# Forgetting-attention logits: the decay moves from two extra contraction rows, and the causal mask from a VectorE add, into a precomputed bias, with heads packed in pairs and a new attention order

A Trainium2 kernel in Tile, reviewed for correctness before it was run.

## The reference

~~~python
import jax, jax.numpy as jnp
from jax import lax
import numpy as np
D_MODEL = 1024
BATCH = 1
SEQ = 256
DEPTH = 2
N_A_LAYERS = DEPTH // 2
N_B_LAYERS = DEPTH - N_A_LAYERS
D_FF = 2816
D_RNN = 1344
N_LRU_BLOCKS = 16
LRU_BLOCK = D_RNN // N_LRU_BLOCKS
CONV_WIDTH = 4
LRU_C = 8.0
N_HEADS = 16
HEAD_DIM = 64
D_ATTN = N_HEADS * HEAD_DIM
Q_BLOCK = 128
EPS = 1e-6
kernel_name = "yoco_rglru_forgetting_attention_macaron"
def rms_norm(x, g):
    xf = x.astype(jnp.float32)
    y = xf * lax.rsqrt(jnp.mean(xf * xf, axis=-1, keepdims=True) + EPS)
    return (y * g.astype(jnp.float32)).astype(x.dtype)
def swiglu(x, w_gate, w_up, w_down):
    return (jax.nn.silu(x @ w_gate) * (x @ w_up)) @ w_down
def causal_depthwise_conv(x, w, b):
    S = x.shape[1]
    xp = jnp.pad(x, ((0, 0), (CONV_WIDTH - 1, 0), (0, 0)))
    y = b
    for k in range(CONV_WIDTH):
        y = y + xp[:, k:k + S] * w[k]
    return y
def rg_lru(x, w_a, b_a, w_x, b_x, lam):
    Bn, S, _ = x.shape
    xb = x.reshape(Bn, S, N_LRU_BLOCKS, LRU_BLOCK)
    r = jax.nn.sigmoid(jnp.einsum('bsnc,ncd->bsnd', xb, w_a).reshape(Bn, S, D_RNN) + b_a)
    i = jax.nn.sigmoid(jnp.einsum('bsnc,ncd->bsnd', xb, w_x).reshape(Bn, S, D_RNN) + b_x)
    log_a = -LRU_C * r.astype(jnp.float32) * jax.nn.softplus(-lam.astype(jnp.float32))
    a = jnp.exp(log_a)
    u = jnp.sqrt(-jnp.expm1(2.0 * log_a)) * (i * x).astype(jnp.float32)
    def combine(c1, c2):
        a1, b1 = c1
        a2, b2 = c2
        return a1 * a2, a2 * b1 + b2
    _, h = lax.associative_scan(combine, (a, u), axis=1)
    return h.astype(x.dtype)
def recurrent_block(x, w_in, conv_w, conv_b, w_a, b_a, w_x, b_x, lam, w_out):
    gx = x @ w_in
    gate, rec = gx[..., :D_RNN], gx[..., D_RNN:]
    rec = causal_depthwise_conv(rec, conv_w, conv_b)
    rec = rg_lru(rec, w_a, b_a, w_x, b_x, lam)
    return (jax.nn.gelu(gate) * rec) @ w_out
def shared_kv(h, g, w_kv, w_f, b_f):
    Bn, S, _ = h.shape
    hn = rms_norm(h, g)
    kv = (hn @ w_kv).reshape(Bn, S, 2, N_HEADS, HEAD_DIM)
    k = kv[:, :, 0].transpose(0, 2, 1, 3)
    v = kv[:, :, 1].transpose(0, 2, 1, 3)
    log_f = jax.nn.log_sigmoid((hn @ w_f + b_f).astype(jnp.float32))
    c = jnp.cumsum(log_f, axis=1).transpose(0, 2, 1)
    return k, v, c
def forgetting_attention(xq, w_q, w_o, k, v, c):
    Bn, S, _ = xq.shape
    q = (xq @ w_q).reshape(Bn, S, N_HEADS, HEAD_DIM).transpose(0, 2, 1, 3) * (HEAD_DIM ** -0.5)
    outs = []
    for blk in range(S // Q_BLOCK):
        q0 = blk * Q_BLOCK
        end = q0 + Q_BLOCK
        logits = jnp.einsum('bhqd,bhkd->bhqk', q[:, :, q0:end], k[:, :, :end]).astype(jnp.float32)
        logits = logits + c[:, :, q0:end, None] - c[:, :, None, :end]
        qpos = q0 + jnp.arange(Q_BLOCK)
        kpos = jnp.arange(end)
        logits = jnp.where(kpos[None, :] <= qpos[:, None], logits, -jnp.inf)
        p = jax.nn.softmax(logits, axis=-1).astype(v.dtype)
        outs.append(jnp.einsum('bhqk,bhkd->bhqd', p, v[:, :, :end]))
    o = jnp.concatenate(outs, axis=2).transpose(0, 2, 1, 3).reshape(Bn, S, D_ATTN)
    return o @ w_o
def setup_inputs(seed: int = 0) -> dict:
    key = jax.random.key(seed)
    ks = iter(jax.random.split(key, 40))
    f32 = jnp.float32
    def nrm(shape, fan_in):
        return jax.random.normal(next(ks), shape, f32) * (fan_in ** -0.5)
    def gain(shape):
        return 1.0 + 0.05 * jax.random.normal(next(ks), shape, f32)
    def small(shape):
        return 0.02 * jax.random.normal(next(ks), shape, f32)
    L, NA, NB = DEPTH, N_A_LAYERS, N_B_LAYERS
    x = jax.random.normal(next(ks), (BATCH, SEQ, D_MODEL), f32)
    u = jax.random.uniform(next(ks), (NA, D_RNN), f32, minval=0.9, maxval=0.999)
    a0 = u ** (1.0 / LRU_C)
    rg_lambda = jnp.log(a0) - jnp.log1p(-a0)
    return {
        "x": x,
        "ffn1_pre_g": gain((L, D_MODEL)),
        "ffn1_w_gate": nrm((L, D_MODEL, D_FF), D_MODEL),
        "ffn1_w_up": nrm((L, D_MODEL, D_FF), D_MODEL),
        "ffn1_w_down": nrm((L, D_FF, D_MODEL), D_FF),
        "ffn1_post_g": gain((L, D_MODEL)),
        "mix_pre_g": gain((L, D_MODEL)),
        "mix_post_g": gain((L, D_MODEL)),
        "ffn2_pre_g": gain((L, D_MODEL)),
        "ffn2_w_gate": nrm((L, D_MODEL, D_FF), D_MODEL),
        "ffn2_w_up": nrm((L, D_MODEL, D_FF), D_MODEL),
        "ffn2_w_down": nrm((L, D_FF, D_MODEL), D_FF),
        "ffn2_post_g": gain((L, D_MODEL)),
        "rg_w_in": nrm((NA, D_MODEL, 2 * D_RNN), D_MODEL),
        "rg_conv_w": nrm((NA, CONV_WIDTH, D_RNN), CONV_WIDTH),
        "rg_conv_b": small((NA, D_RNN)),
        "rg_w_a": nrm((NA, N_LRU_BLOCKS, LRU_BLOCK, LRU_BLOCK), LRU_BLOCK),
        "rg_b_a": small((NA, D_RNN)),
        "rg_w_x": nrm((NA, N_LRU_BLOCKS, LRU_BLOCK, LRU_BLOCK), LRU_BLOCK),
        "rg_b_x": small((NA, D_RNN)),
        "rg_lambda": rg_lambda,
        "rg_w_out": nrm((NA, D_RNN, D_MODEL), D_RNN),
        "kv_norm_g": gain((D_MODEL,)),
        "w_kv": nrm((D_MODEL, 2 * D_ATTN), D_MODEL),
        "w_fgate": nrm((D_MODEL, N_HEADS), D_MODEL),
        "b_fgate": jax.random.uniform(next(ks), (N_HEADS,), f32, minval=1.0, maxval=4.0),
        "attn_w_q": nrm((NB, D_MODEL, D_ATTN), D_MODEL),
        "attn_w_o": nrm((NB, D_ATTN, D_MODEL), D_ATTN),
    }
def reference(x, ffn1_pre_g, ffn1_w_gate, ffn1_w_up, ffn1_w_down, ffn1_post_g,
              mix_pre_g, mix_post_g,
              ffn2_pre_g, ffn2_w_gate, ffn2_w_up, ffn2_w_down, ffn2_post_g,
              rg_w_in, rg_conv_w, rg_conv_b, rg_w_a, rg_b_a, rg_w_x, rg_b_x, rg_lambda, rg_w_out,
              kv_norm_g, w_kv, w_fgate, b_fgate, attn_w_q, attn_w_o):
    h = x
    k = v = c = None
    for layer in range(DEPTH):
        if layer == N_A_LAYERS:
            k, v, c = shared_kv(h, kv_norm_g, w_kv, w_fgate, b_fgate)
        f = swiglu(rms_norm(h, ffn1_pre_g[layer]), ffn1_w_gate[layer], ffn1_w_up[layer], ffn1_w_down[layer])
        h = h + 0.5 * rms_norm(f, ffn1_post_g[layer])
        hn = rms_norm(h, mix_pre_g[layer])
        if layer < N_A_LAYERS:
            j = layer
            m = recurrent_block(hn, rg_w_in[j], rg_conv_w[j], rg_conv_b[j], rg_w_a[j], rg_b_a[j],
                                rg_w_x[j], rg_b_x[j], rg_lambda[j], rg_w_out[j])
        else:
            j = layer - N_A_LAYERS
            m = forgetting_attention(hn, attn_w_q[j], attn_w_o[j], k, v, c)
        h = h + rms_norm(m, mix_post_g[layer])
        f = swiglu(rms_norm(h, ffn2_pre_g[layer]), ffn2_w_gate[layer], ffn2_w_up[layer], ffn2_w_down[layer])
        h = h + 0.5 * rms_norm(f, ffn2_post_g[layer])
    return h
_drawn_inputs = setup_inputs
def setup_inputs(seed=0):
    import zlib
    import numpy as np
    out = dict(_drawn_inputs(seed))
    spreads = {}
    factors = {'rg_b_a': 8.0, 'rg_b_x': 8.0}
    for name, (base, spread) in spreads.items():
        noise = np.random.default_rng([zlib.crc32(name.encode()), seed]).standard_normal(out[name].shape)
        drawn = base * np.exp(spread * noise) if base else spread * noise
        out[name] = __import__('jax').numpy.asarray(drawn.astype(out[name].dtype))
    for name, factor in factors.items():
        out[name] = (out[name] * factor).astype(out[name].dtype)
    return out
~~~

## The kernel before

This version passed the check below.

Parts that the change does not touch are left out, as marked.

~~~python
import math
from contextlib import ExitStack
import concourse.bass as bass
import concourse.tile as tile
from concourse import mybir
from concourse.masks import make_identity
from concourse._compat import with_exitstack
F32 = mybir.dt.float32
F32R = mybir.dt.float32r
BF16 = mybir.dt.bfloat16
AF = mybir.ActivationFunctionType
ALU = mybir.AluOpType
AX = mybir.AxisListType
P = 128
D = 1024
S = 256
DFF = 2816
DRNN = 1344
BLK = 84
RT = 126
NRT = 11
NH = 16
HD = 64
HA = HD + 2
EPS = 1e-6
RAW = 5
WB = 9
HT = 5
LAG = 7
MID = 4
NEG = -1e30
LOAD = 1.9
LATE = 4.0
SHARE = 0.8
def width(i):
    return RT if i < 10 else BLK
@with_exitstack
def trunk_kernel(ctx: ExitStack, tc: tile.TileContext, A: dict, out: bass.AP):
    nc = tc.nc
    ctx.enter_context(nc.allow_non_contiguous_dma(reason="small blocks of the gate weights"))
    ctx.enter_context(tc.manual_schedule(engines={mybir.EngineType.PE}))
    cpool = ctx.enter_context(tc.tile_pool(name="const", bufs=1))
    wpool = ctx.enter_context(tc.tile_pool(name="w", bufs=1))
    hpool = ctx.enter_context(tc.tile_pool(name="h", bufs=1))
    spool = ctx.enter_context(tc.tile_pool(name="small", bufs=4))
    psum = ctx.enter_context(tc.tile_pool(name="psum", bufs=1, space=bass.MemoryType.PSUM))
    uid = [0]
    def nm(s):
        uid[0] += 1
        return f"{s}_{uid[0]}"
    def mmbank():
        return psum.tile([P, 512], F32, tag="mm", name=nm("mm"), bufs=4)
    def gtbank():
        return psum.tile([P, 512], F32, tag="gt", name=nm("gt"), bufs=2)
    def trbank():
        return psum.tile([P, 512], F32, tag="tr", name=nm("tr"), bufs=2)
    pace = {"t": 7.0}
    def tensor_work(n):
        pace["t"] += n * 0.445e-3
    pend = []
    queue = []
    purse = [0.0]
    def defer(n, fn):
        pend.append([n, fn])
    def tick():
        for p in list(pend):
            p[0] -= 1
            if p[0] < 0:
                pend.remove(p)
                p[1]()
        purse[0] = min(purse[0] + SHARE, SHARE)
        if state["p"] >= OPEN:
            prepare_next()
        while queue and purse[0] > 0:
            cost, _, fn = queue.pop(0)
            purse[0] -= cost
            fn()
    def flush(key):
        n = max([i for i, q in enumerate(queue) if q[1] == key], default=-1)
        with tc.high_priority():
            for _ in range(n + 1):
                queue.pop(0)[2]()
    h = [hpool.tile([P, D], F32, tag=f"h{t}", name=f"h{t}") for t in range(2)]
    def load_h(t, a, b, q=nc.sync):
        q.dma_start(h[t][:, a * P:b * P], A["x"][0, t * P:(t + 1) * P, a * P:b * P])
    grow0 = spool.tile([P, 512], F32, tag="junk", name="grow0", bufs=1)[:16, :P]
    nc.scalar.dma_start(grow0, A["ffn1_pre_g"].rearrange("l (k p) -> (l k) p", p=P))
    ident = cpool.tile([P, P], F32, name="ident")
    make_identity(nc, ident)
    identr = cpool.tile([P, P], F32R, name="identr")
    nc.vector.tensor_copy(identr, ident)
    mhalf = cpool.tile([P, 1], F32, name="mhalf")
    nc.gpsimd.memset(mhalf, -0.5)
    warm = cpool.tile([P, 1], F32, name="warm")
    nc.scalar.activation(warm, mhalf, AF.Silu)
    def keep_busy(n):
        ps = trbank()
        for _ in range(n):
            nc.tensor.matmul(ps, nc.const_aps.tensor(1.0, (P, P), BF16), nc.const_aps.tensor(1.0, (P, 512), BF16),
                             start=True, stop=True)
    gT = cpool.tile([P, 56], F32, name="gT")
    def gains_T(rows, n, c):
        tp = trbank()
        nc.tensor.transpose(tp[:, :n], rows, ident[:n, :n])
        nc.vector.tensor_scalar(gT[:, c:c + n], tp[:, :n], 32.0, None, ALU.mult)
    GI = {("ffn1", 0): 0, ("ffn1", 1): 8, ("mix", 0): 16, ("mix", 1): 24,
          ("ffn2", 0): 32, ("ffn2", 1): 40, "kv": 48}
    xhi = hpool.tile([P, 8, S], F32R, name="xhi")
    xlo = hpool.tile([P, 8, S], F32R, name="xlo")
# ... lines 110 to 115 left out
    def new_raw():
        return wpool.tile([P, 1024], F32, tag="raw", name=nm("raw"), bufs=RAW)
    def load_raw(src, parts, n, pieces=1):
        v = new_raw()[:parts, :n]
        if len(src.shape) == 3:
            a, m = src.shape[1] // pieces, n // pieces
            for c in range(pieces):
                nc.sync.dma_start(v[:, c * m:(c + 1) * m].rearrange("p (a b) -> p a b", a=a),
                                  src[:, c * a:(c + 1) * a, :])
        else:
            nc.sync.dma_start(v, src)
        return v
    def split(rawv, parts, n, pieces=1, pin=False):
        u = Unit()
        hi = wpool.tile([P, 1024], F32R, tag="whi", name=nm("whi"), bufs=WB)
        lo = wpool.tile([P, 1024], F32R, tag="wlo", name=nm("wlo"), bufs=WB)
        m = n // pieces
        for c in range(0, n, m):
            up = nc.scalar.activation(hi[:parts, c:c + m], rawv[:, c:c + m], AF.Copy)
            if settled[0] or pin:
                tc.keep_in_program_order(up)
                settled[0] = False
            nc.vector.tensor_tensor(lo[:parts, c:c + m], rawv[:, c:c + m], hi[:parts, c:c + m].bitcast(F32), ALU.subtract)
        u.hi, u.lo = hi[:parts, :n], lo[:parts, :n]
        return u
    def mm3(ps, xh, xl, wh, wl, first, last):
        tensor_work(3 * wh.shape[1])
        nc.tensor.matmul(ps, xh, wh, start=first, stop=False)
        nc.tensor.matmul(ps, xh, wl, start=False, stop=False)
        nc.tensor.matmul(ps, xl, wh, start=False, stop=last)
    def mm3w(ps, wh, wl, xh, xl, first, last):
        tensor_work(3 * xh.shape[1])
        nc.tensor.matmul(ps, wh, xh, start=first, stop=False)
        nc.tensor.matmul(ps, wh, xl, start=False, stop=False)
        nc.tensor.matmul(ps, wl, xh, start=False, stop=last)
    def rstd_of(ss, n, f=1.0, add=nc.gpsimd):
        v = spool.tile([P, 1], F32, tag="nv", name=nm("nv"))
        add.tensor_scalar(v, ss[:, 0:1], ss[:, 1:2] if n == 2 else 0.0, D * EPS * f * f, ALU.add, ALU.add)
        r = spool.tile([P, 1], F32, tag="rstd", name=nm("rstd"), bufs=8)
        nc.gpsimd.tensor_tensor(r, v, mhalf, ALU.pow)
        return r
    def square_sum(src, acc, f=1.0):
        junk = spool.tile([P, D], BF16, tag="junk", name=nm("junk"), bufs=1)
        nc.scalar.activation(junk[:, :src.shape[1]], src, AF.Square, scale=f, accum_out=acc)
    def new_ss():
        return spool.tile([P, 2], F32, tag="ss", name=nm("ss"))
    def to_tp(src, n):
        tp = gtbank()
        for j in range(4):
            nc.tensor.transpose(tp[:, j * P:(j + 1) * P], src[:, n * 512 + j * P:n * 512 + (j + 1) * P], ident)
        return tp
    def x_upper(tp, dest, n):
        gi, xh, xl = dest
        xg = hpool.tile([P, 4, P], F32, tag="t1", name=nm("xg"), bufs=2)
        g = gT[:, gi + 4 * n:gi + 4 * n + 4].unsqueeze(2).to_broadcast([P, 4, P])
        nc.vector.tensor_tensor(xg, tp.rearrange("p (a b) -> p a b", a=4), g, ALU.mult)
        nc.scalar.activation(xh[:, 4 * n:4 * n + 4, :], xg, AF.Copy)
        return xg
    def x_lower(xg, dest, n):
        gi, xh, xl = dest
        nc.vector.tensor_tensor(xl[:, 4 * n:4 * n + 4, :], xg, xh[:, 4 * n:4 * n + 4, :].bitcast(F32), ALU.subtract)
    def to_x(tps, dest):
        with tc.high_priority():
# ... lines 179 to 181 left out
    def to_x_tiles(tps, dest):
# ... lines 183 to 185 left out
        with tc.high_priority():
            for k in range(8):
                src, g = operands(k)
                nc.scalar.activation(xh[:, k, :], src, AF.Copy, scale=g)
            for k in range(8):
                src, g = operands(k)
                nc.vector.scalar_tensor_tensor(xl[:, k, :], src, g, xh[:, k, :].bitcast(F32), ALU.mult, ALU.subtract)
    rs = [None, None]
    settled = [False]
    def stat(t):
        ss = new_ss()
        square_sum(h[t], ss[:, 0:1])
        rs[t] = rstd_of(ss, 1)
    def enter(t, dests, pf, gb, half, last=False, normed=False, wait=3):
# ... lines 200 to 206 left out
        for n in range(2):
            if n == 1 and last:
                r = rstd_of(ss, 2, f, nc.vector)
            t1.append(hpool.tile([P, 512], F32, tag="t1", name=nm("t1"), bufs=2))
# ... lines 211 to 237 left out
        def normed_x():
# ... lines 239 to 243 left out
            for n in range(2):
                hn.append(hpool.tile([P, 512], F32, tag="t1", name=nm("hn"), bufs=2))
# ... lines 246 to 258 left out
        else:
            defer(wait, inputs)
    def gain_bcast(src):
        gb = hpool.tile([P, D], F32, tag="gb", name=nm("gb"), bufs=1)
# ... lines 263 to 268 left out
    OPEN = 4
# ... lines 270 to 273 left out
    near = 3
    def prepare_next(must=False):
        i = state["p"]
        if i >= len(items) or i >= WB and done.get(i - WB, 0) < 2:
# ... lines 278 to 298 left out
    def run(n, lag_in=LAG, lag_out=LAG):
        s = state["a"]
        while state["b"] < n:
# ... lines 302 to 308 left out
            else:
                slot(1, b)
                state["b"] += 1
    def proj_items(w, c0, nn, get_x, post, nk=8):
        kper = min(1024 // nn, 4)
        acc = {}
# ... lines 315 to 336 left out
    def pair_items(wa, wb, c0, nn, get_x, post):
        acc = {}
        for k0 in range(0, 8, 2):
# ... lines 340 to 353 left out
            items.append((prep, work))
    def row_items(w, widths, get_x, post, rows=2, rows0=2, late=False):
        acc = {}
        kept = [[], []]
        nk = len(widths)
        r0 = 0
        for k, kp in enumerate(widths):
# ... lines 361 to 379 left out
            r0 += kp
    def ahead(i, fn):
        prep, work = items[i]
        def both():
# ... lines 384 to 386 left out
    def ffn_items(pool_of, wg, wu, wd, post_g, next_dests, last=False, normed=False):
# ... lines 388 to 390 left out
        def hid_tiles(t):
            if t not in hid:
                hid[t] = (pool_of().tile([P, 22, P], F32R, tag=f"hhi{t}", name=nm("hhi"), bufs=1),
                          pool_of().tile([P, 22, P], F32R, tag=f"hlo{t}", name=nm("hlo"), bufs=1))
            return hid[t]
        def post_gate(c0, nn):
            def f(t, ps):
                s = pool_of().tile([P, 512], F32, tag="sil", name=nm("sil"), bufs=2)
# ... lines 399 to 401 left out
        def post_up(c0, nn):
            alone = nn < 512
            made = []
            def f(t, ps):
                hh, hl = hid_tiles(t)
                s = sil[t][:, :nn]
                pr = pool_of().tile([P, 512], F32, tag="prod", name=nm("prod"), bufs=2)
                nc.vector.scalar_tensor_tensor(pr[:, :nn], ps, rs[t][:, 0:1], s, ALU.mult, ALU.mult)
                if alone:
                    moved = pool_of().tile([P, 512], F32R, tag="sil", name=nm("prr"), bufs=2)
                else:
                    moved = hpool.tile([P, 512], F32R, tag="t1", name=nm("prr"), bufs=2)
# ... lines 414 to 448 left out
    def open_pool(key, name):
        cm = tc.tile_pool(name=name, bufs=1, reuse_waits="tile")
        pools[key] = cm.__enter__()
        return cm
    def other_gains():
        grow = spool.tile([P, 512], F32, tag="junk", name="grow", bufs=1)[:40, :P]
# ... lines 455 to 458 left out
    def log1p_into(dst, e, pool, shape, tag):
        d = pool.tile(shape, F32, name=nm(tag))
        s = pool.tile(shape, F32, name=nm(tag))
        q = pool.tile(shape, F32, name=nm(tag))
        w = pool.tile(shape, F32, name=nm(tag))
# ... lines 464 to 472 left out
    rw_cm = tc.tile_pool(name="rgw", bufs=1)
    rw = rw_cm.__enter__()
    NP = 8 * NRT
    prow = rw.tile([NP, RT], F32, name="prow")
    par = rw.tile([RT, NP], F32, name="par")
    hb = rw.tile([RT, 2 * NRT], F32, name="hb")
    la = rw.tile([RT, NRT], F32, name="la")
    ex = rw.tile([RT, NRT], F32, name="ex")
    sp = rw.tile([RT, NRT], F32, name="sp")
    sp2 = rw.tile([RT, NRT], F32, name="sp2")
    sp4 = rw.tile([RT, NRT], F32, name="sp4")
# ... lines 484 to 509 left out
    GCOLS = [(0, 512), (512, 512), (1024, DRNN - 1024)]
# ... lines 511 to 517 left out
    def add_gate_unit(g, k0, kn):
# ... lines 519 to 521 left out
        def work(t, u):
# ... lines 523 to 528 left out
            if k0 + kn == 8:
                if t not in toks:
                    toks[t] = pools["r"].tile([P, DRNN], F32, name=f"tok{t}")
# ... lines 532 to 569 left out
    def conv(p, ps):
# ... lines 571 to 573 left out
        xc = pools["r"].tile([RT, 2, S], F32, tag="xc", name=nm("xc"), bufs=4)
# ... lines 575 to 586 left out
    def gw_unit(p):
# ... lines 588 to 591 left out
        def prep():
            v = box["w"] = rw.tile([P, 1024], F32, tag="gy", name=nm("gw"), bufs=6)[:w, :2 * m * n]
            nc.gpsimd.memset(v, 0.0)
            for g, name in enumerate(("rg_w_a", "rg_w_x")):
                src = A[name][0]
                o = g * m * n
# ... lines 598 to 604 left out
        def work():
            wv, xc = box["w"], xcs[p]
            flush(("c", p))
            if p >= 3:
                flush(("y", (p - 3) // 2))
            ps = [gtbank() for _ in range(m)]
            def gate(g, j, k, rows, start, stop):
                o = g * m * n + k * n + j * RT
                nc.tensor.matmul(ps[j][:w, g * S:(g + 1) * S], wv[rows, o:o + w], xc[rows, k, :], start=start, stop=stop,
                                 skip_group_check=True)
            for g in range(2):
                for j in range(m):
                    gate(g, j, j, slice(0, w), g == 0, m == 1)
            tick()
            if m == 2:
                for g in range(2):
                    gate(g, 0, 1, slice(0, 64), False, True)
                    gate(g, 1, 0, slice(64, w), False, True)
            th[p] = [pools["r"].tile([RT, 2, S], F32, tag=f"th{g}", name=nm("th"), bufs=3) for g in range(2)]
            for g in range(2):
                for j, i in enumerate(tl):
                    nc.scalar.activation(th[p][g][:w, j, :], ps[j][:w, g * S:(g + 1) * S], AF.Tanh, scale=0.5,
                                         bias=hb[:w, g * NRT + i:g * NRT + i + 1])
            after_gates(p)
            tick()
        ahead(20 + 6 * p, prep)
        gw[p] = work
    def after_gates(p):
        tl, w = tiles_of(p), pw(p)
        m = len(tl)
        z, b, xc = th[p][0][:w, :m, :], th[p][1][:w, :m, :], xcs[p][:w, :m, :]
        box = {}
        def zz():
            if p % 2 == 0:
                tt[p // 2] = pools["r"].tile([RT, 4, S], F32, tag="tt", name=nm("tt"), bufs=3)
            t_ = box["t"] = tt[p // 2][:, 2 * (p % 2):2 * (p % 2) + 2, :]
            for (dst, f, c) in ((t_, AF.Tanh, sp2), (th[p][0], AF.Exp, sp4)):
                for j, i in enumerate(tl):
                    nc.scalar.activation(dst[:w, j, :], th[p][0][:w, j, :], f, bias=c[:w, i:i + 1], scale=c[:w, i:i + 1])
            nc.vector.scalar_tensor_tensor(xc, b, 1.0, xc, ALU.add, ALU.mult)
        def newton():
            nc.vector.tensor_scalar(z, z, 0.5, 0.5, ALU.mult, ALU.add)
            nc.vector.scalar_tensor_tensor(b, box["t"][:w, :m, :], 1.0, z, ALU.add, ALU.mult)
        def newton2():
            nc.vector.scalar_tensor_tensor(b, b, 2.0, z, ALU.subtract, ALU.mult)
            nc.vector.tensor_scalar(z, b, -2.0, -1.0, ALU.mult, ALU.add)
        s = m / 2
        queue.extend([(0.7 * s, ("n", p), zz), (1.0 * s, ("n", p), newton), (1.0 * s, ("n", p), newton2)])
        if p % 2 == 1:
            batch(p // 2)
    def batch(g):
        pairs = [p for p in (2 * g, 2 * g + 1)]
        tps, ys = {}, {}
        def roots():
# ... lines 659 to 661 left out
            while plain:
                v = plain.pop(0)
                tc.keep_in_program_order(nc.scalar.activation(v, v, AF.Gelu_apprx_tanh))
        def u_of(p):
            w, m = pw(p), len(tiles_of(p))
# ... lines 667 to 669 left out
        def scan(p, j):
            w = pw(p)
            v = tt[g][:w, 2 * (p % 2) + j, :]
            nc.vector.tensor_tensor_scan(v, th[p][0][:w, j, :], v, 0.0, ALU.mult, ALU.add)
        def gate_T(t):
            tok = toks[t][:, 4 * g * RT:]
            tp = tps[t] = trbank()
            for j in range(len(pairs) * 2 if g < 2 else 3):
                w = width(4 * g + j)
                nc.tensor.transpose(tp[:w, j * P:(j + 1) * P], tok[:, j * RT:j * RT + w], ident)
        def product(t):
            y = ys[t] = pools["r"].tile([RT, 4, P], F32, tag="y", name=nm("y"), bufs=2)
            if t == 0:
                yy[g] = [rw.tile([P, 1024], F32R, tag="gy", name=nm("y"), bufs=6).rearrange("p (t a b) -> p t a b", t=2, a=4)
                         for _ in range(2)]
            for (a, b, w) in parts_of(g):
                tp = tps[t][:w, a * P:b * P].rearrange("p (a b) -> p a b", a=b - a)
                nc.vector.tensor_tensor(y[:w, a:b, :], tp, tt[g][:w, a:b, t * P:(t + 1) * P], ALU.mult)
                nc.scalar.activation(yy[g][0][:w, t, a:b, :], y[:w, a:b, :], AF.Copy)
        def low(t):
            yh, yl = yy[g]
            for (a, b, w) in parts_of(g):
                nc.vector.tensor_tensor(yl[:w, t, a:b, :], ys[t][:w, a:b, :], yh[:w, t, a:b, :].bitcast(F32), ALU.subtract)
        key = ("y", g)
        q = [(0.0, key, roots)]
        for p in pairs:
            s = len(tiles_of(p)) / 2
            q.append((1.3 * s, key, lambda p=p: u_of(p)))
            q += [(0.72, key, lambda p=p, j=j: scan(p, j)) for j in range(len(tiles_of(p)))]
        q.append((0.0, key, lambda: (gate_T(0), gate_T(1))))
        for t in range(2):
            q.append((0.7, key, lambda t=t: product(t)))
        for t in range(2):
            q.append((0.7, key, lambda t=t: low(t)))
        queue.extend(q)
    def parts_of(g):
        return [(0, 4, RT)] if g < 2 else [(0, 2, RT), (2, 3, BLK)]
    for g in range(2):
        for k0 in range(0, 8, 2):
# ... lines 709 to 711 left out
    for k0 in (0, 3, 6):
        add_gate_unit(2, k0, min(3, 8 - k0))
    add_rec_units(4)
    add_rec_units(5)
# ... lines 716 to 718 left out
    RG_ORDER = ("0g0 0g1 0g2 0g3 0g4 0g5 0g6 0g7 1g0 1g1 r0 1g2 r1 gw0 1g3 1g4 r2 gw1 1g5 1g6 r3 gw2 1g7 "
                "0g8 0g9 0g10 r4 gw3 r5 1g8 gw4 1g9 1g10 gw5").split()
    OUT_ORDER = [0] * 8 + [1] * 6 + [0] * 3 + [1] * 5
# ... lines 722 to 730 left out
    row_items(A["rg_w_out"][0], [width(i) for i in range(NRT)], get_yy,
              lambda t, accs: enter(t, [main_dest(GI[("ffn2", 0)], t)], accs, gbox["mix0"], False))
    ahead(n_rg, load_gb("mix0", A["mix_post_g"][0]))
    n_wout = len(items)
    kv = {}
    zx = [None, None]
    def dests_l1(t):
        zx[t] = (pools["f"].tile([P, 22, P], F32R, tag=f"hhi{t}", name=nm("zhi"), bufs=1),
                 pools["f"].tile([P, 22, P], F32R, tag=f"hlo{t}", name=nm("zlo"), bufs=1))
        return [main_dest(GI[("ffn1", 1)], t), (GI["kv"], zx[t][0][:, :8, :], zx[t][1][:, :8, :])]
    ffn_items(lambda: pools["f"], A["ffn2_w_gate"][0], A["ffn2_w_up"][0], A["ffn2_w_down"][0], A["ffn2_post_g"][0], dests_l1)
    n_ffn2 = len(items)
    def kv_tiles():
        lp = ctx.enter_context(tc.tile_pool(name="kv", bufs=1, reuse_waits="tile"))
        kv["kT"] = lp.tile([HA, NH, S], F32, name="kT")
        kv["v"] = [lp.tile([P, D], F32, name=f"v{t}") for t in range(2)]
        kv["lf"] = [lp.tile([P, NH + 8], F32, name=f"lf{t}")[:, :NH] for t in range(2)]
        kv["c"] = [lp.tile([NH, P], F32, name=f"c{t}") for t in range(2)]
        kv["bfb"] = lp.tile([P, NH], F32, name="bfb")
        for n in ("triu", "mone", "cmask"):
            kv[n] = lp.tile([P, P], F32, name=n)
    def kv_constants():
        keep = tc.keep_in_program_order
        triu, cm = kv["triu"], kv["cmask"]
        keep(nc.gpsimd.dma_start(kv["bfb"], A["b_fgate"].partition_broadcast(P)))
        keep(nc.gpsimd.memset(triu, -1.0))
        keep(nc.gpsimd.affine_select(out=triu, in_=triu, compare_op=ALU.is_ge, fill=0.0, base=0,
                                     pattern=[[1, P]], channel_multiplier=-1))
        keep(nc.gpsimd.memset(kv["mone"], -1.0))
        keep(nc.gpsimd.memset(cm, 0.0))
        keep(nc.gpsimd.affine_select(out=cm, in_=cm, compare_op=ALU.is_ge, fill=NEG, base=0,
                                     pattern=[[-1, P]], channel_multiplier=1))
        keep(nc.gpsimd.memset(kv["kT"][HD:HA, :, :], 1.0))
    def att_rows():
        tc.keep_in_program_order(nc.scalar.activation(warm, mhalf, AF.Exp))
        for t in range(2):
            tc.keep_in_program_order(nc.gpsimd.dma_start(att["q"][t][HD:HD + 1, :, :], kv["c"][t]))
            tc.keep_in_program_order(nc.gpsimd.dma_start(att["q"][t][HD + 1:HA, :, :], kv["mone"][:NH, :]))
    def heads_T(pool, ps, t, n, scale, dst):
        tok = pool.tile([P, 512], F32, tag="prod", name=nm("htok"), bufs=2)
        with tc.high_priority():
            nc.vector.tensor_scalar(tok, ps, rs[t][:, 0:1], scale, ALU.mult, ALU.mult)
        def turn():
            tp = trbank()
            for j in range(4):
                nc.tensor.transpose(tp[:, j * P:(j + 1) * P], tok[:, j * P:(j + 1) * P], ident)
            to = dst[:HD, 8 * n:8 * n + 8, :].rearrange("p (a two) b -> p a two b", two=2)
            with tc.high_priority():
                nc.scalar.activation(to[:, :, 0, :], tp[:HD, :].rearrange("p (a b) -> p a b", a=4), AF.Copy)
                nc.vector.tensor_copy(to[:, :, 1, :], tp[HD:, :].rearrange("p (a b) -> p a b", a=4))
        defer(2, turn)
    def post_k(n):
        return lambda t, ps: heads_T(pools["f"], ps, t, n, 1.0, kv["kT"][:, :, t * P:(t + 1) * P])
    def post_f(t, ps):
        fp = pools["f"]
        z = fp.tile([P, NH], F32, tag="z", name=nm("z"), bufs=2)
        az = fp.tile([P, NH], F32, tag="az", name=nm("az"), bufs=2)
        lp = fp.tile([P, NH], F32, tag="lp", name=nm("lp"), bufs=2)
        nc.vector.scalar_tensor_tensor(z, ps, rs[t][:, 0:1], kv["bfb"], ALU.mult, ALU.add)
        nc.scalar.activation(az, z, AF.Abs)
        nc.scalar.activation(az, az, AF.Tanh, scale=0.5)
        def rest():
            log1p_into(lp, az, fp, [P, NH], "l1")
            nc.vector.tensor_scalar(lp, lp, math.log(2.0), None, ALU.subtract)
            nc.vector.tensor_scalar(z, z, 0.0, -1.0, ALU.min, ALU.mult)
            nc.vector.tensor_tensor(kv["lf"][t], z, lp, ALU.subtract)
            defer(15, lambda: running(t))
        rest()
    def running(t):
        pc = gtbank()
        if t == 1:
            nc.tensor.matmul(pc[:NH, :P], kv["lf"][0], kv["mone"], start=True, stop=False)
        nc.tensor.matmul(pc[:NH, :P], kv["lf"][t], kv["triu"], start=t == 0, stop=True)
        nc.vector.tensor_copy(kv["c"][t], pc[:NH, :P])
        nc.gpsimd.dma_start(kv["kT"][HD + 1:HA, :, t * P:(t + 1) * P], kv["c"][t])
    def z_x(t, k):
        return zx[t][0][:, k, :], zx[t][1][:, k, :]
    VCOLS = [(0, 344), (344, 340), (684, 340)]
    def v_items(c0, n, extra):
        nn = n + extra
        acc = {}
        for k0 in range(0, 8, 2):
            def prep(k0=k0):
                raw = new_raw()
                v = raw[:, :2 * nn].rearrange("p (k n) -> p k n", k=2)
                rows = slice(k0 * P, (k0 + 2) * P)
                nc.sync.dma_start(v[:, :, :n], A["w_kv"][rows, D + c0:D + c0 + n].rearrange("(k p) n -> p k n", p=P))
                if extra:
                    nc.sync.dma_start(v[:, :, n:], A["w_fgate"][rows, :].rearrange("(k p) n -> p k n", p=P))
                return split(raw[:, :2 * nn], P, 2 * nn)
            def work(t, u, k0=k0):
# ... lines 822 to 827 left out
                if k0 == 6:
                    if extra:
                        post_f(t, ps[:, n:])
                    nc.scalar.activation(kv["v"][t][:, c0:c0 + n], ps[:, :n], AF.Copy, scale=rs[t][:, 0:1])
            items.append((prep, work))
    for i, (c0, n) in enumerate(VCOLS):
        v_items(c0, n, NH if i == 0 else 0)
    for n in range(2):
        proj_items(A["w_kv"], n * 512, 512, z_x, post_k(n))
    n_kv = len(items)
    ffn_items(lambda: pools["f"], A["ffn1_w_gate"][1], A["ffn1_w_up"][1], A["ffn1_w_down"][1], A["ffn1_post_g"][1],
              std_dests(GI[("mix", 1)]))
    n_ffn3 = len(items)
    items[n_ffn2:n_kv + 4] = items[n_kv:n_kv + 4] + items[n_ffn2:n_kv]
    att = {}
    def att_tiles():
        ap = pools["a"]
        att["q"] = [ap.tile([HA, NH, P], F32, name=f"qT{t}") for t in range(2)]
        att["oh"] = [ap.tile([P, 8, P], F32R, name=f"oh{t}") for t in range(2)]
        att["ol"] = [ap.tile([P, 8, P], F32R, name=f"ol{t}") for t in range(2)]
    def attention(t):
        ap = pools["a"]
        nk = t + 1
        per = 4 // nk
        mask = kv["cmask"].unsqueeze(1).to_broadcast([P, per, P])
        box = {}
        G = NH // per
        def logits(hg):
            hds = range(hg * per, (hg + 1) * per)
            ps = gtbank().rearrange("p (a b) -> p a b", a=per)
            for j, hd in enumerate(hds):
                nc.tensor.matmul(ps[:, j, :], att["q"][t][:, hd, :], kv["kT"][:, hd, :nk * P], start=True, stop=True)
            nc.vector.tensor_tensor(ps[:, :, t * P:], ps[:, :, t * P:], mask, ALU.add)
            mx = spool.tile([P, 4], F32, tag="mx", name=nm("mx"))
            nc.vector.tensor_reduce(mx[:, :per], ps, AX.X, ALU.max, negate=True)
            if hds[0] % 8 == 0:
                box["sm"] = spool.tile([P, 8], F32, tag="sm", name=nm("sm"))
            pe = ap.tile([P, per, nk * P], F32, tag="pe", name=nm("pe"), bufs=3)
            for j, hd in enumerate(hds):
                nc.scalar.activation(pe[:, j, :], ps[:, j, :], AF.Exp, bias=mx[:, j:j + 1],
                                     accum_out=box["sm"][:, hd % 8:hd % 8 + 1])
            box["pe", hg], box["s", hg] = pe, box["sm"][:, hds[0] % 8:hds[0] % 8 + per]
        def norm(hg):
            pe, sm = box["pe", hg], box["s", hg]
            nc.vector.reciprocal(sm, sm)
            nc.vector.tensor_tensor(pe, pe, sm.unsqueeze(2).to_broadcast([P, per, nk * P]), ALU.mult)
        def turn(hg):
            tp = trbank()
            pev = box["pe", hg].rearrange("p a b -> p (a b)")
            for j in range(4):
                nc.tensor.transpose(tp[:, j * P:(j + 1) * P], pev[:, j * P:(j + 1) * P], ident)
            pT = box["pT", hg] = ap.tile([P, 4, P], F32, tag="pT", name=nm("pT"), bufs=4)
            nc.scalar.activation(pT.rearrange("p a b -> p (a b)"), tp, AF.Copy)
        def values(hg):
            hds = range(hg * per, (hg + 1) * per)
            if hds[0] % 8 == 0:
                box["po"] = mmbank()
            po, pT = box["po"].rearrange("p (a b) -> p a b", a=4), box["pT", hg]
            for j in range(0, per, 2):
                for k in range(nk):
                    for s in range(2):
                        hd = hds[j + s]
                        nc.tensor.matmul(po[s * HD:(s + 1) * HD, hd % 8 // 2, :], kv["v"][k][:, hd * HD:(hd + 1) * HD],
                                         pT[:, (j + s) * nk + k, :], start=k == 0, stop=k == nk - 1)
            if hds[-1] % 8 == 7:
                b = hds[-1] // 8
                oh_v = att["oh"][t][:, 4 * b:4 * b + 4, :].rearrange("p a b -> p (a b)")
                ol_v = att["ol"][t][:, 4 * b:4 * b + 4, :].rearrange("p a b -> p (a b)")
                nc.scalar.activation(oh_v, box["po"], AF.Copy)
                nc.vector.tensor_tensor(ol_v, box["po"], oh_v.bitcast(F32), ALU.subtract)
        return {c: [lambda i=i, f=f: f(i) for i in range(G)] for c, f in zip("lntv", (logits, norm, turn, values))}
    def post_q(n):
        return lambda t, ps: heads_T(pools["a"], ps, t, n, HD ** -0.5, att["q"][t])
    for n in range(2):
        proj_items(A["attn_w_q"][0], n * 512, 512, main_x, post_q(n))
    n_q[0] = len(items)
    row_items(A["attn_w_o"][0], [P] * 8, lambda t, k: (att["oh"][t][:, k, :], att["ol"][t][:, k, :]),
              lambda t, accs: enter(t, [main_dest(GI[("ffn2", 1)], t)], accs, gbox["mix1"], False, wait=4),
              rows0=1, late=True)
    ahead(n_q[0] + 2, load_gb("mix1", A["mix_post_g"][1]))
    n_att = len(items)
    ffn_items(lambda: pools["f"], A["ffn2_w_gate"][1], A["ffn2_w_up"][1], A["ffn2_w_down"][1], A["ffn2_post_g"][1],
              lambda t: None, last=True)
    ATT_ORDER = ("0 0 0 0 0 0 0 l0 0 1 n0 l0 1 t0 1 n0 1 l0 v0 t0 1 n0 l0 1 v0 t0 n0 1 l1 v0 t0 1 n1 l1 v0 0 "
                 "n1 l1 t1 0 n1 l1 t1 0 n1 l1 v1 v1 t1 0 n1 l1 t1 0 n1 l1 v1 v1 t1 0 n1 l1 t1 0 n1 v1 v1 t1 0 "
                 "t1 1 v1 v1 1 1 1 1 1 1 1")
    def half(t, i):
        slot(t, i)
        state["ab"[t]] = i + 1
    begin = tc.manual_schedule()
    begin.__enter__()
    raws = [new_raw() for _ in range(OPEN)]
    def load_w(i, a, b, q=nc.sync):
        q.dma_start(raws[i][:, a * 512:b * 512].rearrange("p (k n) -> p k n", k=b - a),
                          A["ffn1_w_gate"][0, (2 * i + a) * P:(2 * i + b) * P, :512].rearrange("(k p) n -> p k n", p=P))
    load_h(0, 0, 2)
    for s, q in ((0, nc.sync), (256, nc.scalar)):
        q.dma_start(raws[0][:, s:s + 256], A["ffn1_w_gate"][0, :P, s:s + 256])
# ... lines 926 to 935 left out
    parts = [[wpool.tile([P, 1024], F32R, tag=s, name=nm(s), bufs=WB) for s in ("whi", "wlo")] for _ in range(OPEN)]
    def w_up(i, a, b, dve=False):
        c = slice(a * 512, b * 512)
        if dve:
            nc.vector.tensor_copy(parts[i][0][:, c], raws[i][:, c])
        else:
            nc.scalar.activation(parts[i][0][:, c], raws[i][:, c], AF.Copy)
    def w_lo(i, a, b):
        c = slice(a * 512, b * 512)
        nc.vector.tensor_tensor(parts[i][1][:, c], raws[i][:, c], parts[i][0][:, c].bitcast(F32), ALU.subtract)
    tps = {}
    def turn(t, a, b, bank):
        for k in range(a, b):
            tps[t, k] = bank[:, (k - a) * P:(k - a + 1) * P]
            nc.tensor.transpose(tps[t, k], h[t][:, k * P:(k + 1) * P], ident)
    def x_up(t, a, b):
        for k in range(a, b):
            nc.scalar.activation(xhi[:, k, t * P:(t + 1) * P], tps[t, k], AF.Copy,
                                 scale=gT[:, k:k + 1])
    def x_lo(t, a, b):
        for k in range(a, b):
            nc.vector.scalar_tensor_tensor(xlo[:, k, t * P:(t + 1) * P], tps[t, k],
                                           gT[:, k:k + 1], xhi[:, k, t * P:(t + 1) * P].bitcast(F32),
                                           ALU.mult, ALU.subtract)
    def products(t, i, order):
        for c in order.split():
            j = int(c[0])
            k = 2 * i + j
            tensor_work(512)
            nc.tensor.matmul(first_acc[t], main_x(t, k)[c[2] == "l"], parts[i][c[1] == "l"][:, j * 512:(j + 1) * 512],
                             start=k == 0 and c[1:] == "uu", stop=k == 7 and c == order.split()[-1])
    early = [mmbank() for _ in range(2)]
    first_acc.extend(mmbank() for _ in range(2))
    keep_busy(6)
    gains_T(grow0, 16, 0)
    turn(0, 0, 1, gtbank())
    turn(0, 1, 2, gtbank())
    keep_busy(2)
    x_up(0, 0, 2)
    w_up(0, 0, 1, dve=True)
    x_lo(0, 0, 1)
    w_lo(0, 0, 1)
# ... lines 978 to 1008 left out
    products(0, 1, "1uu 1ul")
    turn(0, 4, 8, gtbank())
    products(1, 1, "1uu 1ul")
    products(0, 1, "1lu")
# ... lines 1013 to 1015 left out
    w_lo(2, 0, 2)
    turn(1, 4, 8, gtbank())
    x_lo(0, 4, 8)
    products(0, 2, "0uu 1uu 0lu 1lu 0ul 1ul")
# ... lines 1020 to 1029 left out
    for i in range(2):
        prepare_next(True)
    stat(0)
    stat(1)
    for i in range(2):
        prepare_next(True)
    begin.__exit__(None, None, None)
    for i in range(OPEN):
# ... lines 1038 to 1040 left out
    tc.no_sync_barrier()
    defer(8, other_gains)
    defer(12, rg_params_load)
    defer(40, rg_params)
    run(n_ffn1, lag_in=3, lag_out=8)
    fcm.__exit__(None, None, None)
    rcm = open_pool("r", "rg")
    for name in RG_ORDER:
        if name[0] in "01":
            slot(int(name[0]), rg[name[1:]])
        elif name[0] == "r":
            if name != "r5":
                slot(None, rg[name + "a"])
                slot(None, rg[name + "b"])
            else:
                slot(None, rg["r5a"])
        else:
            gw[int(name[2:])]()
    nxt = [n_rg, n_rg]
# ... lines 1060 to 1090 left out
_INS = ['x', 'ffn1_pre_g', 'ffn1_w_gate', 'ffn1_w_up', 'ffn1_w_down', 'ffn1_post_g', 'mix_pre_g', 'mix_post_g',
# ... lines 1092 to 1094 left out
_OUTS = [((1, 256, 1024), 'float32')]
def kernel(**inputs):
# ... lines 1097 to 1103 left out
    for name in _INS:
        a = _np.ascontiguousarray(inputs[name])
        arrays[f"in_{name}_dram"] = a
        args[name] = nc.dram_tensor(f"in_{name}_dram", a.shape, _mybir.dt.from_np(a.dtype), kind="ExternalInput").ap()
    outs = []
    for i, (shape, dtype) in enumerate(_OUTS):
        dt = _mybir.dt.from_np(_np.dtype(dtype))
        outs.append(nc.dram_tensor(f"out_{i}_dram", shape, dt, kind="ExternalOutput").ap())
# ... lines 1112 to 1117 left out
~~~

## The change

The decay term leaves the logit matmul and, with the causal mask, becomes an additive bias built ahead of time on GpSimd. The bias is kept in SBUF for the first query block and staged through DRAM for the second. Q and K then pack two heads onto 128 partitions, so two 64-row matmuls can share the array and write two different banks. One VectorE instruction adds the bias, negates the result and takes its minimum; `Exp` follows with `scale=-1.0`. `ATT_ORDER` is adjusted to the paired logits.

~~~diff
--- before.py
+++ after.py
@@ -20,9 +20,8 @@
 RT = 126
 NRT = 11
 NH = 16
 HD = 64
-HA = HD + 2
 EPS = 1e-6
 RAW = 5
 WB = 9
 HT = 5
@@ -43,8 +42,9 @@
     wpool = ctx.enter_context(tc.tile_pool(name="w", bufs=1))
     hpool = ctx.enter_context(tc.tile_pool(name="h", bufs=1))
     spool = ctx.enter_context(tc.tile_pool(name="small", bufs=4))
     psum = ctx.enter_context(tc.tile_pool(name="psum", bufs=1, space=bass.MemoryType.PSUM))
+    dram = ctx.enter_context(tc.tile_pool(name="dram", bufs=1, space=bass.MemoryType.DRAM))
     uid = [0]
     def nm(s):
         uid[0] += 1
         return f"{s}_{uid[0]}"
@@ -741,47 +741,63 @@
     ffn_items(lambda: pools["f"], A["ffn2_w_gate"][0], A["ffn2_w_up"][0], A["ffn2_w_down"][0], A["ffn2_post_g"][0], dests_l1)
     n_ffn2 = len(items)
     def kv_tiles():
         lp = ctx.enter_context(tc.tile_pool(name="kv", bufs=1, reuse_waits="tile"))
-        kv["kT"] = lp.tile([HA, NH, S], F32, name="kT")
+        kv["kT"] = lp.tile([P, NH // 2, S], F32, name="kT")
         kv["v"] = [lp.tile([P, D], F32, name=f"v{t}") for t in range(2)]
         kv["lf"] = [lp.tile([P, NH + 8], F32, name=f"lf{t}")[:, :NH] for t in range(2)]
-        kv["c"] = [lp.tile([NH, P], F32, name=f"c{t}") for t in range(2)]
+        kv["cq"] = [lp.tile([P, NH], F32, name=f"cq{t}") for t in range(2)]
         kv["bfb"] = lp.tile([P, NH], F32, name="bfb")
-        for n in ("triu", "mone", "cmask"):
-            kv[n] = lp.tile([P, P], F32, name=n)
+        kv["triu"] = lp.tile([P, P], F32, name="triu")
+        kv["one"] = lp.tile([P, 32], F32, name="one")[:, :1]
+        kv["bias0"] = lp.tile([P, NH, P], F32, name="bias0")
+        kv["rows"] = dram.tile([NH, S], F32, name="crows")
+        kv["bias1"] = dram.tile([P, NH, S], F32, name="bias1d")
     def kv_constants():
         keep = tc.keep_in_program_order
-        triu, cm = kv["triu"], kv["cmask"]
+        triu = kv["triu"]
         keep(nc.gpsimd.dma_start(kv["bfb"], A["b_fgate"].partition_broadcast(P)))
-        keep(nc.gpsimd.memset(triu, -1.0))
+        keep(nc.gpsimd.memset(triu, 1.0))
         keep(nc.gpsimd.affine_select(out=triu, in_=triu, compare_op=ALU.is_ge, fill=0.0, base=0,
                                      pattern=[[1, P]], channel_multiplier=-1))
-        keep(nc.gpsimd.memset(kv["mone"], -1.0))
-        keep(nc.gpsimd.memset(cm, 0.0))
-        keep(nc.gpsimd.affine_select(out=cm, in_=cm, compare_op=ALU.is_ge, fill=NEG, base=0,
-                                     pattern=[[-1, P]], channel_multiplier=1))
-        keep(nc.gpsimd.memset(kv["kT"][HD:HA, :, :], 1.0))
+        keep(nc.gpsimd.memset(kv["one"], 1.0))
+    def only_earlier(v):
+        tc.keep_in_program_order(
+            nc.gpsimd.affine_select(out=v, in_=v, compare_op=ALU.is_ge, fill=NEG, base=0,
+                                    pattern=[[0, 4], [-1, P]], channel_multiplier=1))
+    def key_rows(v, h0, nh, k):
+        tc.keep_in_program_order(nc.gpsimd.dma_start(v, kv["rows"][h0:h0 + nh, k * P:(k + 1) * P].partition_broadcast(P)))
+    parts_of_bias = {}
+    def bias_rows(i):
+        def f():
+            if i == 0:
+                key_rows(kv["bias1"][:, :, :P], 0, NH, 0)
+            v = parts_of_bias[i] = pools["f"].tile([P, 512], F32, tag="sil", name=nm("bp"), bufs=2).rearrange(
+                "p (a b) -> p a b", a=4)
+            key_rows(v, 4 * i, 4, 1)
+        return f
+    def bias_part(i):
+        def f():
+            v = parts_of_bias.pop(i)
+            only_earlier(v)
+            tc.keep_in_program_order(nc.gpsimd.dma_start(kv["bias1"][:, 4 * i:4 * i + 4, P:], v))
+        return f
     def att_rows():
         tc.keep_in_program_order(nc.scalar.activation(warm, mhalf, AF.Exp))
-        for t in range(2):
-            tc.keep_in_program_order(nc.gpsimd.dma_start(att["q"][t][HD:HD + 1, :, :], kv["c"][t]))
-            tc.keep_in_program_order(nc.gpsimd.dma_start(att["q"][t][HD + 1:HA, :, :], kv["mone"][:NH, :]))
-    def heads_T(pool, ps, t, n, scale, dst):
-        tok = pool.tile([P, 512], F32, tag="prod", name=nm("htok"), bufs=2)
+        tc.keep_in_program_order(nc.gpsimd.dma_start(att["bias1"], kv["bias1"]))
+    def heads_T(pool, ps, t, n, scale, dst, tag, bufs):
+        tok = pool.tile([P, 512], F32, tag=tag, name=nm("htok"), bufs=bufs)
         with tc.high_priority():
             nc.vector.tensor_scalar(tok, ps, rs[t][:, 0:1], scale, ALU.mult, ALU.mult)
         def turn():
             tp = trbank()
             for j in range(4):
                 nc.tensor.transpose(tp[:, j * P:(j + 1) * P], tok[:, j * P:(j + 1) * P], ident)
-            to = dst[:HD, 8 * n:8 * n + 8, :].rearrange("p (a two) b -> p a two b", two=2)
             with tc.high_priority():
-                nc.scalar.activation(to[:, :, 0, :], tp[:HD, :].rearrange("p (a b) -> p a b", a=4), AF.Copy)
-                nc.vector.tensor_copy(to[:, :, 1, :], tp[HD:, :].rearrange("p (a b) -> p a b", a=4))
+                nc.scalar.activation(dst[:, 4 * n:4 * n + 4, :], tp.rearrange("p (a b) -> p a b", a=4), AF.Copy)
         defer(2, turn)
     def post_k(n):
-        return lambda t, ps: heads_T(pools["f"], ps, t, n, 1.0, kv["kT"][:, :, t * P:(t + 1) * P])
+        return lambda t, ps: heads_T(pools["f"], ps, t, n, 1.0, kv["kT"][:, :, t * P:(t + 1) * P], "prod", 2)
     def post_f(t, ps):
         fp = pools["f"]
         z = fp.tile([P, NH], F32, tag="z", name=nm("z"), bufs=2)
         az = fp.tile([P, NH], F32, tag="az", name=nm("az"), bufs=2)
@@ -796,14 +812,25 @@
             nc.vector.tensor_tensor(kv["lf"][t], z, lp, ALU.subtract)
             defer(15, lambda: running(t))
         rest()
     def running(t):
-        pc = gtbank()
+        pc, pq = gtbank(), gtbank()
+        one = kv["one"].to_broadcast([P, P])
         if t == 1:
-            nc.tensor.matmul(pc[:NH, :P], kv["lf"][0], kv["mone"], start=True, stop=False)
+            nc.tensor.matmul(pc[:NH, :P], kv["lf"][0], one, start=True, stop=False)
         nc.tensor.matmul(pc[:NH, :P], kv["lf"][t], kv["triu"], start=t == 0, stop=True)
-        nc.vector.tensor_copy(kv["c"][t], pc[:NH, :P])
-        nc.gpsimd.dma_start(kv["kT"][HD + 1:HA, :, t * P:(t + 1) * P], kv["c"][t])
+        if t == 1:
+            nc.tensor.matmul(pq[:, :NH], one, kv["lf"][0], start=True, stop=False)
+        nc.tensor.matmul(pq[:, :NH], kv["triu"], kv["lf"][t], start=t == 0, stop=True)
+        ct = pools["f"].tile([NH, P], F32, name=f"c{t}")
+        nc.vector.tensor_copy(ct, pc[:NH, :P])
+        nc.vector.tensor_copy(kv["cq"][t], pq[:, :NH])
+        nc.gpsimd.dma_start(kv["rows"][:, t * P:(t + 1) * P], ct)
+        if t == 0:
+            for h0 in range(0, NH, 4):
+                v = kv["bias0"][:, h0:h0 + 4, :]
+                key_rows(v, h0, 4, 0)
+                defer(30 + h0, lambda v=v: only_earlier(v))
     def z_x(t, k):
         return zx[t][0][:, k, :], zx[t][1][:, k, :]
     VCOLS = [(0, 344), (344, 340), (684, 340)]
     def v_items(c0, n, extra):
@@ -837,37 +864,56 @@
     n_kv = len(items)
     ffn_items(lambda: pools["f"], A["ffn1_w_gate"][1], A["ffn1_w_up"][1], A["ffn1_w_down"][1], A["ffn1_post_g"][1],
               std_dests(GI[("mix", 1)]))
     n_ffn3 = len(items)
+    for i in range(4):
+        ahead(n_ffn3 - 18 + 4 * i, bias_rows(i))
+        ahead(n_ffn3 - 15 + 4 * i, bias_part(i))
     items[n_ffn2:n_kv + 4] = items[n_kv:n_kv + 4] + items[n_ffn2:n_kv]
     att = {}
     def att_tiles():
         ap = pools["a"]
-        att["q"] = [ap.tile([HA, NH, P], F32, name=f"qT{t}") for t in range(2)]
+        att["q"] = [ap.tile([P, NH // 2, P], F32, name=f"qT{t}") for t in range(2)]
+        att["bias1"] = ap.tile([P, NH, S], F32, name="bias1")
         att["oh"] = [ap.tile([P, 8, P], F32R, name=f"oh{t}") for t in range(2)]
         att["ol"] = [ap.tile([P, 8, P], F32R, name=f"ol{t}") for t in range(2)]
     def attention(t):
         ap = pools["a"]
         nk = t + 1
         per = 4 // nk
-        mask = kv["cmask"].unsqueeze(1).to_broadcast([P, per, P])
+        bias = kv["bias0"] if t == 0 else att["bias1"]
+        w = nk * P
         box = {}
         G = NH // per
         def logits(hg):
-            hds = range(hg * per, (hg + 1) * per)
-            ps = gtbank().rearrange("p (a b) -> p a b", a=per)
-            for j, hd in enumerate(hds):
-                nc.tensor.matmul(ps[:, j, :], att["q"][t][:, hd, :], kv["kT"][:, hd, :nk * P], start=True, stop=True)
-            nc.vector.tensor_tensor(ps[:, :, t * P:], ps[:, :, t * P:], mask, ALU.add)
-            mx = spool.tile([P, 4], F32, tag="mx", name=nm("mx"))
-            nc.vector.tensor_reduce(mx[:, :per], ps, AX.X, ALU.max, negate=True)
-            if hds[0] % 8 == 0:
+            if hg % 2:
+                return
+            h0 = hg * per
+            ps = [gtbank() for _ in range(2)]
+            def logit(hd):
+                j = (hd - h0) // 2
+                return ps[hd % 2][:, j * w:(j + 1) * w]
+            for hd in range(h0, h0 + 2 * per):
+                r = slice(hd % 2 * HD, (hd % 2 + 1) * HD)
+                nc.tensor.matmul(logit(hd), att["q"][t][r, hd // 2, :], kv["kT"][r, hd // 2, :w], start=True, stop=True,
+                                 skip_group_check=True)
+            if h0 % 8 == 0:
                 box["sm"] = spool.tile([P, 8], F32, tag="sm", name=nm("sm"))
-            pe = ap.tile([P, per, nk * P], F32, tag="pe", name=nm("pe"), bufs=3)
-            for j, hd in enumerate(hds):
-                nc.scalar.activation(pe[:, j, :], ps[:, j, :], AF.Exp, bias=mx[:, j:j + 1],
-                                     accum_out=box["sm"][:, hd % 8:hd % 8 + 1])
-            box["pe", hg], box["s", hg] = pe, box["sm"][:, hds[0] % 8:hds[0] % 8 + per]
+            for g in (hg, hg + 1):
+                hds = range(g * per, (g + 1) * per)
+                mx = spool.tile([P, 8], F32, tag="mx", name=nm("mx"))
+                pe = ap.tile([P, per, w], F32, tag="pe", name=nm("pe"), bufs=3)
+                for j, hd in enumerate(hds):
+                    nc.vector.tensor_tensor_reduce(pe[:, j, :], logit(hd), bias[:, hd, :], -1.0, -NEG, ALU.add, ALU.min,
+                                                   mx[:, j:j + 1])
+                cq = kv["cq"][t][:, h0 + (g - hg) * per:h0 + (g - hg) * per + per]
+                nm_q = mx[:, 4:]
+                nc.vector.tensor_tensor(nm_q[:, :per], mx[:, :per], cq, ALU.add)
+                nc.vector.tensor_tensor(nm_q[:, :per], nm_q[:, :per], cq, ALU.subtract)
+                for j, hd in enumerate(hds):
+                    nc.scalar.activation(pe[:, j, :], pe[:, j, :], AF.Exp, bias=nm_q[:, j:j + 1], scale=-1.0,
+                                         accum_out=box["sm"][:, hd % 8:hd % 8 + 1])
+                box["pe", g], box["s", g] = pe, box["sm"][:, hds[0] % 8:hds[0] % 8 + per]
         def norm(hg):
             pe, sm = box["pe", hg], box["s", hg]
             nc.vector.reciprocal(sm, sm)
             nc.vector.tensor_tensor(pe, pe, sm.unsqueeze(2).to_broadcast([P, per, nk * P]), ALU.mult)
@@ -896,9 +942,9 @@
                 nc.scalar.activation(oh_v, box["po"], AF.Copy)
                 nc.vector.tensor_tensor(ol_v, box["po"], oh_v.bitcast(F32), ALU.subtract)
         return {c: [lambda i=i, f=f: f(i) for i in range(G)] for c, f in zip("lntv", (logits, norm, turn, values))}
     def post_q(n):
-        return lambda t, ps: heads_T(pools["a"], ps, t, n, HD ** -0.5, att["q"][t])
+        return lambda t, ps: heads_T(pools["a"], ps, t, n, HD ** -0.5, att["q"][t], "pT", 4)
     for n in range(2):
         proj_items(A["attn_w_q"][0], n * 512, 512, main_x, post_q(n))
     n_q[0] = len(items)
     row_items(A["attn_w_o"][0], [P] * 8, lambda t, k: (att["oh"][t][:, k, :], att["ol"][t][:, k, :]),
@@ -907,11 +953,11 @@
     ahead(n_q[0] + 2, load_gb("mix1", A["mix_post_g"][1]))
     n_att = len(items)
     ffn_items(lambda: pools["f"], A["ffn2_w_gate"][1], A["ffn2_w_up"][1], A["ffn2_w_down"][1], A["ffn2_post_g"][1],
               lambda t: None, last=True)
-    ATT_ORDER = ("0 0 0 0 0 0 0 l0 0 1 n0 l0 1 t0 1 n0 1 l0 v0 t0 1 n0 l0 1 v0 t0 n0 1 l1 v0 t0 1 n1 l1 v0 0 "
-                 "n1 l1 t1 0 n1 l1 t1 0 n1 l1 v1 v1 t1 0 n1 l1 t1 0 n1 l1 v1 v1 t1 0 n1 l1 t1 0 n1 v1 v1 t1 0 "
-                 "t1 1 v1 v1 1 1 1 1 1 1 1")
+    ATT_ORDER = ("0 0 0 0 0 0 0 l0 0 1 n0 l0 1 1 t0 n0 1 l0 v0 1 t0 n0 l0 1 v0 n0 1 t0 l1 1 v0 t0 n1 l1 0 v0 "
+                 "n1 l1 t1 0 n1 l1 t1 0 n1 l1 v1 v1 t1 0 n1 l1 t1 0 n1 l1 v1 v1 t1 0 n1 l1 t1 0 n1 v1 v1 0 t1 1 "
+                 "t1 v1 1 v1 1 1 1 1 1 1")
     def half(t, i):
         slot(t, i)
         state["ab"[t]] = i + 1
     begin = tc.manual_schedule()
~~~

## The check

The check is the build for the chip, then a run in the instruction-level simulator with its race detector on. The run must end, and the outputs must be finite and agree with the reference within bounds. The ways it can end:

A. it passes
B. a data race: two accesses to the same memory (SBUF, PSUM or DRAM) that nothing orders, a PSUM bank conflict among them
C. a semaphore race: a wait that different increments can meet, or an increment or clear that is not ordered with a wait and can change what the wait sees
D. deadlock or hang: instructions wait on each other for ever, whether the build finds the cycle, the simulator stops, or the run times out
E. NaN or inf turns up in an output or on the way
F. wrong values: finite, but they differ from the reference by more than the check allows
G. a read of memory that was never written or still holds another tile's data, or an access out of bounds
H. the build refuses the kernel: no space, an operand or instruction that the hardware rules do not allow, or a check of the builder such as low-precision accumulation
I. the chip stops the program with an error

## The review, before the run

**Sign and mask.** `kv["lf"]` holds minus log f, because `z` becomes -min(z,0) and `lp` is subtracted. With `triu` now +1, `rows` holds -c_k and `cq` holds -c_q. Softmax ignores a per-query shift, so qk - c_k is enough. Adding and then subtracting `cq` only perturbs the common shift, which the row sum cancels.

`only_earlier` keeps p - b >= 0. That is right for the diagonal block of either query tile, and key block 0 stays unmasked for t=1. The reduce yields -(qk + bias) and its minimum, starting from 1e30. Masked entries reach `Exp` near -1e30 and give 0. This rests on `tensor_tensor_reduce` applying `scale` after `op0`.

**Layout.** A transpose of 128 token columns puts heads 2a and 2a+1 on partitions 0-63 and 64-127. `dst[:, 4 * n:4 * n + 4, :]` therefore matches `r` and `hd // 2`. Both operands start at the same partition.

**PSUM.** Even heads go to `ps[0]` and odd heads to `ps[1]`. Concurrent row tiles thus never share a bank, which the Trainium skill's PSUM page requires. Each region is a single start/stop matmul, and per*w = 512 fills one bank. In `running`, `pc` and `pq` sit in separate banks, and `start` is true only on the first matmul of each.

**Slots of `pe` (3).** The third `l0` needs pe0 free, and `t0` precedes it. The first `l1` follows turn 2, so pe1 and pe2 are free. At the third `l1` the second new tile waits for turn'0, which comes later in PE order. The logit matmuls do not need that tile, and turn'0 needs norm'0 and a `tr` bank, which earlier copies give back, so PE proceeds and the wait resolves. The fifth and seventh `l1` repeat this with turn'2 and turn'4.

**Slots of `pT` (4).** `htok` now shares this tag. The last q tile lives beside at most pT2, pT3 and pT'0, with pT2 freed by values(2) and pT3 by values(3). The count stays within four.

**`mm` banks (4).** The first output-projection `0` now precedes the last `v0`. It reads `oh[0]` block 0, which values(1) wrote. Live banks are one `po`, two accumulators and at most one q bank being evacuated. Near the end, two row-0 accumulators, one `po` and two row-1 accumulators exceed four. PE then waits for `enter(0)` to evacuate, and nothing visible makes that depend on later PE work.

**Order string.** It holds four each of l0/n0/t0/v0 and eight each of l1/n1/t1/v1. Each row has eight q items and eight output items. The q half needed by the third `l0` and the fifth `l1` is transposed several slots earlier.

**DRAM staging.** `rows` is written in `running` and read by `key_rows`; both ends are pool tiles, so Tile orders them. `bias1` is filled by `bias_rows(0)` and four `bias_part` calls, the last in the preparation of item n_ffn3-3. The whole-tile read is in `att_rows`, which needs the attention tiles. The reorder of `items` ends at n_kv+4, before these indices.

**`sil` (2).** bp0 may be live while the last gate/up chunk still uses this tag. Its release needs only GpSimd and DMA work, and one slot can serve `s` and then `prr`. bias_part(i) precedes bias_rows(i+1).

**Space.** The kv pool falls by about 1.8 KB. The attention pool rises by about 4 KB to 55,296 bytes, close to the FFN pool at roughly 55,170 bytes. The larger of the two plus kv is below the old peak. My total is near 212,000 bytes, against the roughly 208 KiB usable in the Trainium skill's SBUF page.

**Uninitialised reads.** Only column 0 of `one` is written, and only that column is broadcast. Only `nm_q[:, :per]` and `mx[:, :per]` are read.

Least trusted: the `tensor_tensor_reduce` call (argument order, scale, `min` accumulation), then slot ordering around `sil` and `pe`.

A 0.75, B 0.04, C 0.01, D 0.06, E 0.01, F 0.05, G 0.02, H 0.05, I 0.01

Forecast: A

## The result

The version passed the check. It also gave the right result on a Trainium2 chip.

## Why

The run ended, raced nothing, and gave the right result in the simulator and on a chip. No run with a part left out is shown, so the reasons below come from the code.

**Two row tiles and their banks.** Even heads lie on partitions 0-63 and odd heads on 64-127, by `r = slice(hd % 2 * HD, (hd % 2 + 1) * HD)`. Their matmuls may overlap in the array. `ps[hd % 2]` sends each half to its own bank. Keeping the old single `ps[:, j, :]` with the packed layout would have put both row tiles into one bank. Every logit region is one matmul with `start=True, stop=True`, so a later start in the same bank clears no sum that is still growing.

**Head layout.** `heads_T` transposes 128 token columns at a time, so block j of half n carries heads 8n+2j and 8n+2j+1. `dst[:, 4 * n:4 * n + 4, :]` stores it at index 4n+j, which is `hd // 2`. Q and K use the same function, so their halves agree.

**Sign and mask.** `kv["lf"]` is minus log f and `triu` is now +1, so the bias is -c_k. The instruction gives -(qk + bias), and its `min`, seeded with 1e30, is minus the row maximum. `Exp` with `scale=-1.0` and that minimum, as `nm_q`, for its bias gives the softmax numerator. Masked entries sit near +1e30 before `Exp` and become 0. Leaving `triu` at -1 would have given finite wrong values. Keeping `scale` at 1 would have made `Exp` overflow on the masked entries. The signature of `tensor_tensor_reduce` is not printed; the right result fits the scale acting after the add.

The term c_q is constant along a row and cancels. Adding and subtracting `cq` changes only the common shift.

**Bias through DRAM.** `rows` is written in `running`, and `key_rows` reads the same slices afterwards. `bias_rows(0)` fills the first key block of `bias1`. The four `bias_part` calls fill the second; the last is attached to item `n_ffn3 - 3`, ahead of the attention projections. The reads of `rows` and `bias1` are of DRAM tiles, so Tile can order them. Emitting `att_rows` before the last `bias_part` would have removed that order. The call of `att_rows` is in a left-out line.

**Slots of `pe`.** A pair takes two of three slots at once. In `ATT_ORDER` the first `t0` stands before the third `l0`, and the third `t0` before the first `l1`. At the third `l1`, the second new tile takes the slot of row 1's first `pe`. Its holder in code order is the first `l1`, and its last reader is the first `t1`, which follows the third `l1`. The VectorE write therefore waits for those transposes. The transposes need the first `n1`, which comes earlier, and a `tr` bank, which earlier copies give back; the logit matmuls do not need the tile. PE gets through and the wait ends. The fifth and seventh `l1` repeat this with the third and fifth `t1`. A PE step between such an `l1` and its `t1` that needed the waiting tile would have closed a cycle.

**`mm` banks.** Row 0's two accumulators finish at the last `0`. By then row 1's second `po` already holds a bank, taken at the fifth `v1`, and row 1's two accumulators make five against four. The visible code hands the first pair to `enter`; the lines that read it out are left out.

**Not settled.** The exact SBUF margin, the tick at which each deferred call runs, and the occupancy of `sil` depend on left-out lines. The pass shows only that they suffice.

## On a chip

The check counts a PSUM bank conflict as a data race, but nothing printed shows whether its detector sees two row tiles of TensorE writing one bank × quadrant. The Trainium skill's PSUM page says that such writes end in an error or, for very short matmuls, silently wrong sums. Here the code's `ps[hd % 2]` keeps the two apart, and the chip run gave the right result. How far timing varies over repeated chip runs is not run.

## The review in hindsight

The forecast was right. The steps that decided it were the sign chain from `kv["lf"]` to `scale=-1.0`, the bank split "Even heads go to `ps[0]` and odd heads to `ps[1]`", and the count of `pe` slots against `ATT_ORDER`. That count found the three places where a tile waits for a later transpose, and it checked that the transpose did not need the waiter.

The review named `tensor_tensor_reduce` as least trusted and said that the sign rested on `scale` acting after `op0`. The printed code cannot close this; only the runs support it.

Two steps are softer than the rest. "My total is near 212,000 bytes" leaves under 1 KB against about 208 KiB. The words "nothing visible makes that depend on later PE work" leave the left-out lines unchecked. The result contradicts neither, but does not confirm the figures.

## What to carry to other kernels

When matmuls of one tiling mode are packed on different partition halves, check that their outputs go to different PSUM banks or quadrants, or that a wait or an explicit drain orders them, and that both operands use the same half. When a step starts to take two slots at once, recount the slots against the order string, and for each wait on a later step check that the later step does not need the waiter. When a term moves from a matmul into a bias, follow its sign through every negation up to the exponential.
